# A change to a kernel

A Trainium2 kernel in raw Bass. Each change is traced through the code before it is run; then its result is given, and at the end why.

## The inputs

From the reference program:

~~~python
D_MODEL = 1024
BATCH = 1
SEQ = 256
DEPTH = 2
CTX_LEN = 256
GRID_W = 64
EPS = 1e-6
A_HEADS = 4
A_QK = 128
A_V = 256
A_WIDTH = A_HEADS * A_V
A_CHUNK = 64
F_BIAS_LO = 3.0
F_BIAS_HI = 6.0
B_HEADS = 8
B_QK = 64
B_V = 128
B_WIDTH = B_HEADS * B_V
B_QBLOCK = 128
ROPE_AXIS_DIM = B_QK // 2
ROPE_THETA = 10000.0
C_GROUPS = 4
C_GROUP_DIM = 256
C_WIDTH = C_GROUPS * C_GROUP_DIM
N_BRANCH = 3
COL_SIZES = (
    A_HEADS * A_QK, A_HEADS * A_QK, A_WIDTH, 4 * A_HEADS, A_WIDTH, A_WIDTH,
    B_HEADS * 2 * B_QK, B_HEADS * 2 * B_QK, B_WIDTH, B_WIDTH,
    C_WIDTH, C_WIDTH,
    N_BRANCH * D_MODEL,
)
D_IN = 2 * A_HEADS * A_QK + 3 * A_WIDTH + 4 * A_HEADS + 4 * B_HEADS * B_QK + 2 * B_WIDTH + 2 * C_WIDTH + N_BRANCH * D_MODEL
HEAD_DIM = 64
MEM_LEN = 256
Q_BLOCK = 128
NEG = -1e30
A_HEADS_2 = 8
A_KV_HEADS = 2
B_KV_HEADS = 2
B_WINDOW = 128
C_HEADS = 8
C_Q_RANK = 256
C_KV_RANK = 128
C_NOPE = 64
C_ROPE = 32
C_V = 64
D_HEADS = 8
D_WIN_R = 8
D_WIN_C = 16
X_HEADS = 4
def setup_inputs(seed=0):
    out = dict(first_inputs(seed))
    for name, value in second_inputs(seed + 1).items():
        if name != "x":
            out[name + "_2"] = value
    return out
def setup_inputs(seed=0):
    import zlib
    import numpy as np
    out = dict(_drawn_inputs(seed))
    spreads = {}
    factors = {'norm_w': 7.103,
     'a_norm_w': 8.0,
     'q_norm_w': 8.0,
     'k_norm_w': 8.0,
     'lambda_q1': 6.69,
     'lambda_k1': 5.162,
     'lambda_q2': 5.05,
     'lambda_k2': 6.487,
     'subln_w': 8.0,
     'g_mix_2': 3.146,
     'g_qa_2': 8.0,
     'g_ka_2': 8.0,
     'sink_b_2': 64.0,
     'g_cq_2': 8.0,
     'g_ckv_2': 8.0,
     'rpb_d_2': 4.803,
     'g_xq_2': 7.324,
     'g_mem_2': 4.435,
     'g_ffn_2': 3.16}
    for name, (base, spread) in spreads.items():
        noise = np.random.default_rng([zlib.crc32(name.encode()), seed]).standard_normal(out[name].shape)
        drawn = base * np.exp(spread * noise) if base else spread * noise
        out[name] = jnp.asarray(drawn.astype(out[name].dtype))
    for name, factor in factors.items():
        out[name] = (out[name] * factor).astype(out[name].dtype)
    return out
~~~

## The kernel

This version passes the check below. Parts that the changes do not touch are left out, as marked.

~~~python
import math
from contextlib import ExitStack
import numpy as np
import concourse.bass as bass
from concourse import mybir
F32 = mybir.dt.float32
F32R = mybir.dt.float32r
I32 = mybir.dt.int32
ALU = mybir.AluOpType
ACT = mybir.ActivationFunctionType
AX = mybir.AxisListType.X
EPS = 1e-6
# ... lines 13 to 22 left out
def plan_units():
    us = []
    def add(tag, parts, k0=0, kn=8, kind="conv"):
# ... lines 26 to 47 left out
    for l in range(2):
# ... lines 49 to 51 left out
        qk = lambda h: add("a_qk", [("w_in", l, r(128 * h, 128 * h + 128)),
# ... lines 53 to 143 left out
    def mark(self, *events, by=1):
        self.n += by
        for event in events:
            self.at[event] = self.n
        return self.sem, by
# ... lines 149 to 154 left out
    def wait_ge(self, signal, *events):
        if not self.real:
            return
        v = max(signal.at[event] for event in events)
        if self.seen.get(signal.name, 0) < v:
            self.seen[signal.name] = v
            self.x.wait_ge(signal.sem, v)
    def wait_own(self, signal):
        if self.real and signal.n and self.seen.get(signal.name, 0) < signal.n:
            self.seen[signal.name] = signal.n
            self.x.wait_ge(signal.sem, signal.n)
def program(nc, wpk, xin, memt, vec, tabs, tabs2, rpb, out):
    units = plan_units()
    place, seen_tags = {}, {}
    for u, (tag, kind, *_) in enumerate(units):
        place[tag, seen_tags.setdefault(tag, 0)] = u
# ... lines 171 to 178 left out
    with ctx:
        def sb(name, shape, dt=F32):
            return ctx.enter_context(nc.sbuf_tensor(name, shape, dt))
        def signal(name):
            return Signal(name, ctx.enter_context(nc.semaphore(name)))
        PS = ctx.enter_context(nc.psum_tensor("PS", [128, 8, 512], F32))
        X = sb("X", [128, 8, 512])
        HY = sb("HY", [128, 2, 8192], F32R)
        Y = sb("Y", [128, 8, 512])
# ... lines 188 to 192 left out
        TM = sb("TM", [128, 10 * 1024])
        TMG = sb("TMG", [128, 1536])
        rows = sb("rows", [128, 512])
        wtab = sb("wtab", [128, 512])
        colC = sb("colC", [128, 64])
        colS = sb("colS", [128, 64])
# ... lines 199 to 205 left out
        pe_step = signal("pe_step")
        hi_split = signal("hi_split")
        act_step = signal("act_step")
        lo_split = signal("lo_split")
        dve_step = signal("dve_step")
# ... lines 211 to 213 left out
        consts_in, rest_in, x_in, mem_in, memory_out, neg_out, bias_out, bias_in, result_out = (
# ... lines 215 to 221 left out
        ident, o1024, o64, o128, o256, one = (tab(n) for n in (128, 1, 2, 1, 4, 4))
        CS = tab(1536).rearrange("p (t c) -> p t c", t=2)
        rope1 = tab(512).rearrange("p (t c) -> p t c", t=2)
        perm1, mf, mb = tab(128), tab(128), tab(128)
# ... lines 226 to 230 left out
        def tm(off, shape):
            n = int(np.prod(shape))
            v = TM[:, off:off + n]
            if len(shape) == 2:
                v = v.rearrange("p (a b) -> p a b", a=shape[0])
            elif len(shape) == 3:
                v = v.rearrange("p (a b c) -> p a b c", a=shape[0], b=shape[1])
            return v
        def bank(b):
            return PS[:, b]
# ... lines 241 to 245 left out
        Yf = Y[:].rearrange("p k t -> p (k t)")
# ... lines 247 to 279 left out
        mem_sq = TMG[:, 512:1536].rearrange("p (a t) -> p a t", a=4)
# ... lines 281 to 285 left out
        BB = Y[:].rearrange("p (q a) (h r k) -> p q (a h) r k", q=2, h=2, r=4)
        def lay(l):
# ... lines 288 to 294 stand in the diff
        dirs = (slice(0, 4), slice(32, 36))
# ... lines 296 to 321 stand in the diff
        b_v = [tm(4608 + 1024 * i, [4, 2, 128]) for i in range(2)]
        b_z = [tm(6656 + 1024 * i, [4, 2, 128]) for i in range(2)]
        b_wt = [tm(8704 + 512 * i, [512]) for i in range(2)]
        b_yt = [x.rearrange("p (i c) -> p i c", i=4) for x in (tm(9728, [512]), TMG[:, 1024:1536])]
        b_p = TMG[:, 0:1024].rearrange("p (m k) -> p m k", m=2)
# ... lines 327 to 334 left out
        def b_chunk(l, n):
            p, c = divmod(n, B_PER[l])
            i0 = 2 * l
# ... lines 338 to 416 left out
        def written(s, n_heads):
            last = n_heads // 2
# ... lines 419 to 438 left out
        def tensor_program(P):
            free = {}
            def mm(o, l, r, start=True, stop=True):
                return P.x.matmul(o, l, r, start=start, stop=stop)
            def turned(o, i):
                p = i.shape[0]
                return P.x.transpose(o, i, ident[0:p, 0:p])
# ... lines 446 to 488 left out
            def spread(b, y, n, g, at_, *events):
                m = 128 // g
                for i in range(n // 128):
                    c = y[:, at_ + g * i:at_ + g * i + g]
                    for q in range(g):
                        t = mm(bank(b)[m * q:m * q + m, 128 * i:128 * i + 128], c[:, q:q + 1].to_broadcast([128, m]), ident)
                t.then_inc(*pe_step.mark(*events))
            def ada_unit(q):
# ... lines 497 to 500 left out
                    P.wait_ge(*row_copied(q - 1))
                elif q >= 2:
# ... lines 503 to 509 stand in the diff
                w = unit_view(first_slots[early[u]] if u in early else raw[:, ring_slot(u)], u)
                for k in range(8):
                    j = 32 * (k % 4)
                    t = mm(bank(ada_bank(q))[j:j + 32, 0:256], scv[:, k], w[:, k, 0:256], k < 4, k >= 4)
                t.then_inc(*pe_step.mark(("ada_row", q), ("unit", u)))
            def ada_turn(q):
# ... lines 516 to 518 left out
                if 15 <= q < 21:
                    P.wait_ge(*free[6])
# ... lines 521 to 524 left out
            def lam(l):
# ... lines 526 to 528 left out
                mm(bank(6)[:, 0:2], one[0:64, 0:1].to_broadcast([64, 128]), small[0:64, 0:2]).then_inc(*pe_step.mark(("lam", l)))
# ... lines 530 to 566 left out
            def branch_a(l):
                t0, N = lay(l)
                i0 = t0 // 128
# ... lines 570 to 577 left out
                def first_units(lag):
                    ug, uq = place["gate", l], place["a_qk", 4 * l]
                    if l:
                        keep(6, 2)
                    for k in range(8 + lag):
                        if k < 8:
                            chunk(bank(2), ug, 0, k, 0, 512, ("gate", l), ("unit", ug))
                        if k == lag and l == 0:
                            P.wait_ge(act_step, ("mem_v", 1))
# ... lines 587 to 596 stand in the diff
                    u = place["a_v", 4 * l + h]
                    o = a_v_bank(l, h, b)
                    if o == b:
                        P.wait_ge(act_step, (("a_q", "a_k")[b], l, h))
                    for i in range(2):
                        proj_k(bank(o)[:, 256 * i:256 * i + 256], u, H, ready, 8, 128 * (2 * b + i), ("a_v", l, h, b),
# ... lines 603 to 609 left out
                    v_half(0, b)
                def columns():
# ... lines 612 to 618 stand in the diff
                if l == 0:
                    columns()
                def o_gate(h):
                    u = place["a_o", 4 * l + h]
                    for c in range(2):
                        P.wait_ge(act_step, ("a_v", l, h, c))
                        proj_t(bank(c)[:, 0:N], u, 128 * c, 128, H, ready, 0, 8, t0, N, ("a_o", l, h, c), *([("unit", u)] if c else []))
                o_gate(0)
# ... lines 627 to 666 stand in the diff
            def outputs_turned(l, h):
                i0 = 2 * l
                P.wait_ge(act_step, ("a_hn", l, h))
                for c in range(2):
                    for i in range(i0, 4):
                        t = turned(bank(4 + c)[:, 128 * (i - i0):128 * (i - i0) + 128], a_h[:, i, 128 * c:128 * c + 128])
                    t.then_inc(*pe_step.mark(("a_yt", l, h, c)))
            def h_ready(l):
                return lambda k: (dve_step, ("H", l, k))
            def merge(l, br, last):
                t0, N = lay(l)
                def gate(u, c, j, *events):
                    if j >= 2:
                        P.wait_ge(act_step, ("m_gate", l, br, j - 2))
                    elif br == "a":
                        P.wait_ge(dve_step, ("a_z", l, 3, j))
                    else:
                        P.wait_ge(act_step, ("c_z", l, 3, j))
                    proj_t(bank(j % 2)[:, 0:N], u, c, 128, H, h_ready(l), 0, 8, t0, N, ("m_gate", l, br, j), *events)
                def value(u, c, j, *events):
# ... lines 687 to 693 stand in the diff
                    proj_t(bank(2 + j % 2)[:, 0:N], u, c, 128, YB, lambda k: ((dve_step if br == "a" else pool_step), ("YB", l, br, k)), 0, 8, t0, N,
                           ("m_value", l, br, j), *events)
                for j in range(8):
                    u = place["m_" + br, 8 * l + j]
                    if j == 0 and br == "a":
                        gate(u, 0, 0)
                        gate(u, 128, 1, ("unit", u))
                        last(3)
# ... lines 702 to 777 left out
            def slot_b(l, n):
                t0, N = lay(l)
                if pg := B_OUT[l].get(n):
                    P.wait_ge(dve_step, ("b_yo", l, *pg))
                    P.wait_ge(*free[6])
# ... lines 783 to 805 left out
                if pj := B_VALUES[l].get(n):
# ... lines 807 to 812 left out
                    for kb in range(nk // 128):
                        t = mm(bank(5)[:, 128 * i:128 * i + 128], b_wt[pj[1] % 2][:, 128 * kb:128 * kb + 128], b_v[pj[0] % 2][:, kb, a],
                               kb == 0, kb == nk // 128 - 1)
                    t.then_inc(*pe_step.mark(("b_pv", l, *pj)))
# ... lines 817 to 823 stand in the diff
                    keep(3, 5)
                P.wait_ge(*free[6])
                if l == 0:
                    for t_ in range(2):
                        for c, cols in enumerate((ident, perm1)):
                            mm(bank(6)[:, 128 * c + 64 * t_:128 * c + 64 * t_ + 64], rope1[0:64, c, 128 * t_:128 * t_ + 128],
# ... lines 830 to 835 left out
                for n in range(B_BASE[l]):
# ... lines 837 to 839 left out
                    if (a := B_QK[l].get(n % B_PER[l])) is not None:
                        for c, x in enumerate("qk"):
                            P.wait_ge(pool_step, ("b_ready", l, p, x, 1))
                            P.wait_ge(*free[6 + c])
# ... lines 844 to 848 left out
                    if half == 0:
                        if kind == "k":
                            P.wait_ge(*free[b])
# ... lines 852 to 1003 left out
            def heads(stage, n_heads, qf, kf, vf, ofun, first_s, first_t, ofree, need, between=None):
# ... lines 1005 to 1022 left out
                def denominators(p):
# ... lines 1024 to 1026 left out
                    for qt in range(2):
                        for h in (2 * p, 2 * p + 1):
# ... lines 1029 to 1031 left out
                            if qt:
                                t.then_inc(*pe_step.mark((stage, "den", h)))
# ... lines 1034 to 1041 left out
                def turns(p):
                    for h in (2 * p, 2 * p + 1):
                        P.wait_ge(act_step, (stage, "exp", h))
                        P.wait_ge(act_step, (stage, "wt", h - 2)) if p else first_t(h)
                        for kb in range(2):
                            for qt in range(2):
                                t = turned(bank(4 + h % 2)[:, 256 * kb + 128 * qt:256 * kb + 128 * qt + 128],
                                           SM[h % 4][:, qt, 128 * kb:128 * kb + 128])
                        t.then_inc(*pe_step.mark((stage, "wt", h)))
# ... lines 1051 to 1166 left out
            def latent_attention():
# ... lines 1168 to 1185 left out
                for i in range(4):
# ... lines 1187 to 1196 left out
                    if i == 1:
                        P.wait_ge(dve_step, "kr")
                        mm(bank(7)[64:96, 0:256], permc[64:96, 64:96], kr[64:96, 0]).then_inc(*pe_step.mark("kr_rot"))
# ... lines 1200 to 1372 left out
        def scalar_program(A):
            def act(o, i, f, *events, **kw):
                return A.x.activation(o, i, f, **kw).then_inc(*act_step.mark(*events))
# ... lines 1376 to 1398 left out
            def used(tag, j):
                convert(unit_after(place[tag, j]))
            def row(q):
                A.wait_ge(pe_step, ("ada_row", q))
# ... lines 1403 to 1415 left out
            def lam(l):
                if l:
                    A.wait_ge(dve_step, ("lam", l - 1))
                A.wait_ge(pe_step, ("lam", l))
                act(small[:, 2:4], bank(6)[:, 0:2], ACT.Exp, ("lam", l))
# ... lines 1421 to 1429 stand in the diff
                def v_half(h, b):
                    A.wait_ge(projected, ("a_v", l, h, b))
                    if h:
                        A.wait_ge(pe_step, ("a_out", l, h - 1, 3))
                    act(a_v[:, 2 * b:2 * b + 2, 0:256], v2(a_v_bank(l, h, b)), ACT.Copy, ("a_v", l, h, b))
                    if b:
                        used("a_v", 4 * l + h)
                A.wait_ge(projected, ("gate", l))
# ... lines 1438 to 1444 stand in the diff
                A.wait_own(act_step)
                act(a_g[:, 0], a_gt, ACT.Abs)
                A.wait_own(act_step)
                act(a_g[:, 0], a_g[:, 0], ACT.Exp, scale=-1.0)
# ... lines 1449 to 1455 stand in the diff
                    A.wait_ge(dve_step, ("a_cc", l))
                    for d in range(2):
                        act(a_cm[:, 4 * d:4 * d + 4, :], bank(7 - d)[:, 16:32].rearrange("p (j h) -> p j h", h=4), ACT.Exp,
                            ("a_cm", l), scale=-1.0)
# ... lines 1460 to 1464 left out
                def o_gate(h):
                    for c in range(2):
                        A.wait_ge(projected, ("a_o", l, h, c))
                        if h:
                            A.wait_ge(dve_step, ("a_y", l, h - 1, 1))
                        act(a_g[:, c, 0:N], bank(c)[:, 0:N], ACT.Tanh, ("a_o", l, h, c), scale=0.5)
# ... lines 1471 to 1513 stand in the diff
                    if l:
                        A.wait_ge(mem_in, "all")
                        if h >= 2:
                            A.wait_ge(dve_step, ("gmem", "squares", h - 1))
                        act(g_sq if h else g_sum, MT[:, 2 * h:2 * h + 2], ACT.Square, ("gmem", "square", h))
# ... lines 1519 to 1524 left out
            def merge(l, br, last):
# ... lines 1526 to 1537 left out
                def merged(ks):
# ... lines 1539 to 1577 left out
            def slot_b(l, n, chunk=None):
# ... lines 1579 to 1594 left out
                if pj := B_SCORES[l].get(n):
# ... lines 1596 to 1601 left out
                    for m in range(2):
                        act(b_p[:, m, 0:nk], bank(2 + m)[:, 0:nk], ACT.Exp, ("b_exp", l, *pj), bias=colS[:, 34 + m:35 + m],
                            scale=0.125, accum_out=colS[:, 36 + m:37 + m])
# ... lines 1605 to 1614 left out
            def chunk_b(l, n):
                p, kind, t_ = b_chunk(l, n)
                i = t_ // 2
                if t_ % 2:
                    A.wait_ge(projected, ("b_" + kind, l, p, t_))
                    src = bank(b_bank(l, kind, i))
                    if kind in "qk":
# ... lines 1622 to 1624 left out
                        else:
                            A.wait_ge(dve_step, ("YB", l, "a", 6))
                            A.wait_ge(pe_step, ("a_yt", l, 3, 1))
# ... lines 1628 to 1652 left out
            def branch_c(l):
# ... lines 1654 to 1667 left out
                def last(g):
# ... lines 1669 to 1761 left out
            def heads(stage, n_heads, masked, scale, sink, between):
                def first(h):
# ... lines 1764 to 1767 left out
                    for qt in range(2):
                        act(P_[:, qt], s[:, qt], ACT.Exp, (stage, "exp", h), bias=nb[:, qt:qt + 1],
                            scale=1.0 if masked(h) else scale(h, qt), accum_out=sm_[:, qt:qt + 1])
# ... lines 1771 to 1907 left out
            def second_block(l):
# ... lines 1909 to 1914 left out
                def queries(j):
                    A.wait_ge(projected, ("xq", l, j))
                    act(Q[:, 2 * j:2 * j + 2], v2(j), ACT.Copy, ("xq", l, j))
# ... lines 1918 to 1972 left out
            for k in range(8):
                A.wait_ge(x_in, "all")
# ... lines 1975 to 2015 left out
        def vector_program(D):
            def tt(o, a, b, op, *events):
                return D.x.tensor_tensor(o, a, b, op).then_inc(*dve_step.mark(*events))
            def ts(o, a, x1, x2, op0, op1, *events):
                if op1 is None:
                    return D.x.tensor_scalar(o, a, x1, None, op0).then_inc(*dve_step.mark(*events))
                return D.x.tensor_scalar(o, a, x1, x2, op0, op1).then_inc(*dve_step.mark(*events))
            def stt(o, a, s, b, op0, op1, *events):
                return D.x.scalar_tensor_tensor(out=o, in0=a, scalar=s, in1=b, op0=op0, op1=op1).then_inc(*dve_step.mark(*events))
            def cp(o, i, *events):
                return D.x.tensor_copy(o, i).then_inc(*dve_step.mark(*events))
# ... lines 2027 to 2034 left out
            def used(tag, j):
                convert(unit_after(place[tag, j]))
# ... lines 2037 to 2095 left out
            def ada_row(q):
                D.wait_ge(pe_step, ("ada_row", q))
# ... lines 2098 to 2107 left out
            def normalised(k):
                D.wait_ge(act_step, ("rs", 0))
                if k >= 4:
                    D.wait_ge(pe_step, ("ada_row", 0))
# ... lines 2112 to 2141 left out
            def branch_a(l):
                t0, N = lay(l)
                i0 = t0 // 128
# ... lines 2145 to 2153 left out
                D.x.memset(a_z[:, 1], 0.0).then_inc(*dve_step.mark())
# ... lines 2155 to 2166 left out
                if l == 0:
                    used("a_qk", 0)
                if l:
                    used_part("a_v", 4, 0)
                else:
                    used("a_v", 0)
                D.wait_ge(pe_step, ("a_cols", l))
                for d in range(2):
# ... lines 2175 to 2203 stand in the diff
                    D.wait_own(dve_step)
# ... lines 2205 to 2223 stand in the diff
                    root(colS[:, 28 + i0:32], colS[:, 20 + i0:24], colS[:, 24 + i0:28], ("a_root", l, h), eps=64 * EPS)
                    if h < 3:
                        used("a_qk", 4 * l + h + 1)
                        outputs(l, h)
                        if l == 0:
                            used("a_v", h + 1)
# ... lines 2230 to 2236 left out
            def outputs(l, h):
                t0, N = lay(l)
                for c in range(2):
                    D.wait_ge(pe_step, ("a_yt", l, h, c))
# ... lines 2241 to 2245 left out
            def merge(l, br):
                t0, N = lay(l)
                def value(j):
# ... lines 2249 to 2251 left out
                    if br == "a":
                        if l == 0 and j == 0:
                            D.wait_ge(neg_out, "all")
# ... lines 2255 to 2257 left out
                def merged(ks):
                    for k in ks:
                        D.wait_ge(act_step, ("merged", l, k))
# ... lines 2261 to 2312 left out
            def slot_b(l, n, chunk=None, unit=()):
                t0, N = lay(l)
                st = colS
                def shares(p, j):
                    nk, i = b_tile(l, j)[2], 36 + 4 * (b_group(l, p, j // 4) % 2) + j % 4
                    D.wait_ge(act_step, ("b_exp", l, p, j))
                    D.x.reciprocal(st[:, 38:39], st[:, 37:38]).then_inc(*dve_step.mark())
# ... lines 2320 to 2326 left out
                if pj := B_SCORES[l].get(n):
                    a, t_, nk = b_tile(l, pj[1])
                    D.wait_ge(pe_step, ("b_s", l, *pj))
                    D.x.reduce_max(st[:, 32:34], PS[:, 2:4, 0:nk], AX).then_inc(*dve_step.mark())
# ... lines 2331 to 2352 left out
            def chunk_b(l, n):
                p, kind, t_ = b_chunk(l, n)
                i, i0 = t_ // 2, l
                if t_ % 2:
                    src = bank(b_bank(l, kind, i))
# ... lines 2358 to 2494 left out
            def heads(stage, n_heads, scale, mask, sink, between=None):
                def first(h):
# ... lines 2497 to 2500 left out
                    src, sc_ = Sv, scale(h)
                    if mask(h) is not None:
# ... lines 2503 to 2505 left out
                        src, sc_ = P_, 1.0
                        D.wait_own(dve_step)
                    D.x.reduce_max(mx, src, AX).then_inc(*dve_step.mark())
# ... lines 2509 to 2520 left out
                def share(h):
# ... lines 2522 to 2528 left out
                    if h >= 4:
                        D.wait_ge(pe_step, (stage, "den", h - 4))
                    D.x.reciprocal(rc, sm_).then_inc(*dve_step.mark((stage, "rc", h)))
                def normed_out(i):
                    h = last_head(stage, i)
                    D.wait_ge(pe_step, (stage, "pv", h))
                    D.wait_ge(act_step, (stage, "den", i))
# ... lines 2536 to 2578 left out
            def resid(stage, tag, base, n_units, cols, name):
# ... lines 2580 to 2585 left out
                def squares_of(a, z):
                    for k in range(a, z):
                        squared(name, k)
# ... lines 2589 to 2674 left out
            def latent_attention():
# ... lines 2676 to 2683 left out
                D.x.reciprocal(eps8[:, 0:2], invsq).then_inc(*dve_step.mark())
# ... lines 2685 to 2726 left out
                D.wait_ge(bias_in, "all")
# ... lines 2728 to 2733 left out
            def second_block(l):
                if l == 0:
# ... lines 2736 to 2740 left out
                    D.x.reciprocal(invsq, invsq).then_inc(*dve_step.mark())
# ... lines 2742 to 2759 left out
                def scaled(j):
                    D.wait_ge(act_step, ("gu_low", l, j))
                    if j >= 4:
                        D.wait_ge(pool_step, ("mid", l, j - 4))
                    tt(g_of(j), gu_banks(j)[:, :, 0:256], low_sums[j % 2], ALU.add, ("gu_sum", l, j))
                    D.wait_ge(act_step, ("rs", f"gffn{l}"))
                    D.wait_own(dve_step)
                    tt(g_of(j), g_of(j), rs2x2, ALU.mult, ("gu_in", l, j))
# ... lines 2768 to 2839 left out
            D.wait_ge(act_step, ("scaled", 7))
            for k in range(0, 8, 2):
                tt(n_x[:, k:k + 2], X2[:, k:k + 2], bank(6)[:, 0:256].unsqueeze(1).to_broadcast([128, 2, 256]), ALU.mult, ("out", k + 1))
        def pool_program(G):
            def tt(o, a, b, op, *events):
                return G.x.tensor_tensor(o, a, b, op).then_inc(*pool_step.mark(*events))
# ... lines 2846 to 2862 left out
            def branch_b(l):
                G.wait_ge(rest_in, "all")
# ... lines 2865 to 2947 left out
            G.wait_ge(act_step, ("ada_row", NADA - 1))
# ... lines 2949 to 2957 left out
        def sync_program(S):
# ... lines 2959 to 2973 left out
            def bias(i):
                if i < 8:
                    S.x.dma_start(bass.AP(tensor=scratch.tensor, offset=scratch.offset + 8 * 4096 + 64 * i,
                                          ap=[[4097, 49], [512, 8], [1, 16]]),
                                  bass.AP(tensor=rpb.tensor, offset=rpb.offset + (i + 3) * 31 + 7,
                                          ap=[[0, 49], [465, 8], [1, 16]])).then_inc(*bias_out.mark("all", by=16))
# ... lines 2980 to 2987 left out
            S.x.dma_start(ident, tabs[:, 0:128]).then_inc(*consts_in.mark("first", by=16))
            S.x.dma_start(MEM, memt.rearrange("(k p) t -> p k t", p=128)).then_inc(*mem_in.mark("head", by=16))
            for u in range(len(units)):
                load(u)
                if u == place["mem_k", 1]:
                    S.x.dma_start(X[:], xin.rearrange("(k p) t -> p k t", p=128)).then_inc(*x_in.mark("all", by=16))
                if u == place["a_v", 0]:
# ... lines 2995 to 2997 left out
                    S.x.dma_start(memory_d, MEM).then_inc(*memory_out.mark("all", by=16))
                    S.wait_ge(memory_out, "all")
                    S.x.dma_start(T[:, 140:140 + NT1 - 768], tabs[:, 768:NT1]).then_inc(*rest_in.mark("all", by=16))
# ... lines 3001 to 3004 left out
                if u in bias_after:
                    S.wait_ge(neg_out, "all")
                    bias(bias_after.index(u))
                if u == place["a_qk", 5]:
                    S.wait_ge(dve_step, ("H", 1, 7))
                    S.x.dma_start(MT, memt.rearrange("(k p) t -> p k t", p=128)).then_inc(*mem_in.mark("all", by=16))
# ... lines 3011 to 3016 left out
                if u == place["ab_out", 1]:
                    S.wait_ge(dve_step, ("merged", 1, 7))
                    S.wait_ge(act_step, ("merged", 1, 7))
                    S.wait_ge(bias_out, "all")
                    for qt in range(2):
                        for i in range(2):
                            rr = 2 * qt + i
                            S.x.dma_start(BB[64 * i:64 * i + 64, qt], scratch[:, :, 4 - rr:8 - rr, :]).then_inc(*bias_in.mark("all", by=16))
            for k in range(0, 8, 2):
                S.wait_ge(dve_step, ("out", k + 1))
                S.x.dma_start(out.rearrange("(k p) t -> p k t", p=128)[:, k:k + 2], n_x[:, k:k + 2]).then_inc(*result_out.mark("all", by=16))
            S.wait_ge(result_out, "all")
# ... lines 3029 to 3090 left out
        P = np.zeros((128, 128))
# ... lines 3092 to 3115 left out
def kernel(**inputs):
# ... lines 3117 to 3121 left out
    for at, src in ((0, 0), (32, 8), (64, 4), (96, 12)):
        wg[:, :, at:at + 4] = ins["w_in"][:, :, 2048 + src:2052 + src]
        bif[:, at:at + 4] = ins["b_if"][:, src:src + 4]
    rows = []
# ... lines 3126 to 3129 left out
    src = dict(ins, w_gate=wg, w_out_ab_p=ins["w_out_ab_2"][:, rows])
# ... lines 3131 to 3175 left out
~~~

## The check

Each version is built for the chip and then run in the instruction-level simulator with its race detector on. The run must end, and the outputs must be finite and agree with the reference within bounds. A version can fail by a data race, a semaphore race, a deadlock, NaN or inf, wrong values, a read of memory that it has not written, or a refusal by the build. The simulator fills memory that was never written with NaN and refuses most reads of bytes that still belong to an earlier tile.

## Change 1, to the kernel above

~~~diff
--- before.py
+++ after.py
@@ -288,7 +288,7 @@
             t0 = 0 if l == 0 else 256
             return t0, 512 - t0
         GROUPS = ((0, 0), (1, 256))
-        a_qk, a_v, a_f, a_b = tm(0, [2, 512]), tm(1024, [4, 257]), tm(2052, [4, 512]), tm(4100, [4, 512])
+        a_qk, a_v, a_f, a_b = tm(0, [2, 512]), tm(1024, [4, 256]), tm(2052, [4, 512]), tm(4100, [4, 512])
         a_dirs = (a_f, a_b)
         a_g, a_z, a_h, a_rr = tm(6148, [2, 512]), tm(7172, [2, 512]), tm(8196, [4, 256]), tm(8196, [2, 512])
         a_gt, a_junk = TMG[:, 0:512], TMG[:, 512:768]
@@ -296,26 +296,31 @@
         a_i = [a_gt[p] for p in dirs]
         a_fg = [a_z[p, 0] for p in dirs]
         a_zero = [a_z[p, 1] for p in dirs]
-        a_r = [rows[p] for p in dirs]
+        a_c = [rows[p] for p in dirs]
         a_m = [a_g[p, 0] for p in dirs]
-        a_c = [a_rr[p, 1] for p in dirs]
+        a_r = [a_rr[p, 1] for p in dirs]
         a_bs = [a_rr[p, 0] for p in dirs]
         a_cc = colC[:, 0:32]
         a_cm = colC[:, 32:64].rearrange("p (j h) -> p j h", h=4)
-        a_spans = ({0: ((128, 512),), 1: ((256, 512),), 2: ((384, 512),), 3: ()},
-                   {0: ((256, 512),), 1: ((0, 128), (256, 512)), 2: (), 3: ((256, 384),)})
-        a_valid = ({0: ((0, 512),), 1: ((128, 512),), 2: ((256, 512),), 3: ((384, 512),)},
-                   {0: ((0, 128), (256, 512)), 1: ((0, 512),), 2: ((256, 384),), 3: ((256, 512),)})
-        a_keys = ([[0], [0, 1], [0, 1, 2], [0, 1, 2, 3]], [[0, 1], [1], [0, 1, 2, 3], [0, 1, 3]])
-        def a_banks(l, i):
-            b = 2 + 2 * ((i - 2 * l) % 3)
-            return PS[:, b:b + 2]
+        a_spans = ({0: (), 1: ((0, 128),), 2: ((0, 256),), 3: ((0, 384),)},
+                   {0: ((128, 256),), 1: (), 2: ((0, 256), (384, 512)), 3: ((0, 256),)})
+        a_valid = ({i: (0, 128 * i + 128) for i in range(4)}, {0: (0, 256), 1: (128, 256), 2: (0, 512), 3: (0, 512)})
+        a_masks = (mb, mf)
+        a_diagonals = [TM[:, o:o + 2560].rearrange("p (i c) -> p i c", c=640)[:, :, 0:128] for o in (2052, 4100)]
+        a_w = (a_b[:, 0, 0:256], a_f[:, 1, 0:256], a_b[:, 2], a_f[:, 3])
+        a_den = colS[:, 8:16].rearrange("p (d i) -> p d i", d=2)
+        def a_keys(i):
+            return 256 if i < 2 else 512
+        def a_turn_bank(i):
+            return bank(4)[:, 256 * i:256 * i + 256] if i < 2 else bank(4 + i)
+        def a_wt(i):
+            return Yf[:, 512 * i:512 * i + a_keys(i)]
+        def a_out_bank(i):
+            return bank(2 + i // 2)[:, 256 * (i % 2):256 * (i % 2) + 256]
         def a_v_bank(l, h, b):
             return 4 if l and h == b == 0 else b
-        def a_col(d, j, h):
-            return a_cc[:, 16 * d + 4 * j + h:16 * d + 4 * j + h + 1]
-        def a_lo(j, t0):
-            return max(t0, 256 if j >= 2 else 0)
+        def a_col(d, i, h):
+            return a_cc[:, 16 * d + 4 * i + h:16 * d + 4 * i + h + 1]
         b_qn = [tm(1024 * c, [4, 256]) for c in range(2)]
         b_m2 = tm(2048, [2, 256])
         b_qt = [tm(2560 + 1024 * a, [2, 512]) for a in range(2)]
@@ -503,7 +508,7 @@
                     P.wait_ge(*row_copied(q - 2))
                 if q == 8:
                     P.wait_ge(*row_copied(7))
-                    P.wait_ge(dve_step, ("a_h", 0, 3, 3))
+                    P.wait_ge(act_step, ("a_wt", 0, 3, 3))
                 if q >= 16:
                     P.wait_ge(*free[7])
                     free[7] = row_copied(q)
@@ -587,10 +592,12 @@
                         if k >= lag:
                             chunk(bank(0)[:, 0:N], uq, 0, k - lag, t0, N, ("a_q", l, 0))
                             chunk(bank(1), uq, 128, k - lag, 0, 512, ("a_k", l, 0), ("unit", uq))
-                def qk_unit(h):
+                def queries(h):
                     u = place["a_qk", 4 * l + h]
                     P.wait_ge(dve_step, ("a_z", l, h - 1, 0))
                     proj_t(bank(0)[:, 0:N], u, 0, 128, H, ready, 0, 8, t0, N, ("a_q", l, h))
+                def keys(h):
+                    u = place["a_qk", 4 * l + h]
                     P.wait_ge(dve_step, ("a_z", l, h - 1, 1))
                     proj_t(bank(1), u, 128, 128, H, ready, 0, 8, 0, 512, ("a_k", l, h), ("unit", u))
                 def v_half(h, b):
@@ -612,7 +619,7 @@
                     P.wait_ge(dve_step, ("a_rc", l))
                     for d in range(2):
                         for j in range(4):
-                            for q, src in enumerate((a_c[d], a_m[d])):
+                            for q, src in enumerate((a_r[d], a_m[d])):
                                 t = P.x.transpose(bank(7 - d)[:, 16 * q + 4 * j:16 * q + 4 * j + 4], src[:, 128 * j:128 * j + 128],
                                                   ident[dirs[d], dirs[d]])
                     t.then_inc(*pe_step.mark(("a_cols", l)))
@@ -627,40 +634,59 @@
                 if l:
                     keep(5, 4)
                     columns()
+                def turns(h):
+                    for i in range(i0, 4):
+                        P.wait_ge(dve_step, ("a_w", l, h, i))
+                        for k in range(0, a_keys(i), 128):
+                            t = turned(a_turn_bank(i)[:, k:k + 128], a_w[i][:, k:k + 128])
+                        t.then_inc(*pe_step.mark(("a_turned", l, h, i)))
+                def outs(h):
+                    P.wait_ge(act_step, ("a_v", l, h, 1))
+                    for i in range(i0, 4):
+                        P.wait_ge(act_step, ("a_wt", l, h, i))
+                        last = a_keys(i) // 128 - 1
+                        for j in range(last + 1):
+                            t = mm(a_out_bank(i), a_wt(i)[:, 128 * j:128 * j + 128], a_v[:, j], j == 0, j == last)
+                        t.then_inc(*pe_step.mark(("a_out", l, h, i)))
                 for h in range(4):
                     if h:
-                        P.wait_ge(dve_step, ("a_h", l, h - 1, 3))
+                        P.wait_ge(act_step, ("a_hn", l, h - 1))
                     for d in range(2):
-                        t = mm(bank(2 + d)[:, t0:512], ident[dirs[d], 32 * d + h:32 * d + h + 1].to_broadcast([4, 128]), a_r[d][:, t0:512])
+                        t = mm(bank(2 + d), ident[dirs[d], 32 * d + h:32 * d + h + 1].to_broadcast([4, 128]), a_c[d])
                     t.then_inc(*pe_step.mark(("a_pick", l, h)))
                     P.wait_ge(act_step, ("a_k", l, h))
                     if h:
                         P.wait_ge(dve_step, ("a_y", l, h - 1, 1))
                     else:
                         P.wait_ge(act_step, ("a_cm", l))
-                    for j in range(4):
-                        lo = a_lo(j, t0)
-                        mm(bank(4 + j)[:, lo:512], a_qk[:, 1, 128 * j:128 * j + 128], a_qk[:, 0, lo:512]).then_inc(
-                            *pe_step.mark(("a_s", l, h, j)))
+                    for i in range(i0, 4):
+                        n = a_keys(i)
+                        mm(bank(4 + i)[:, 0:n], a_qk[:, 0, 128 * i:128 * i + 128], a_qk[:, 1, 0:n]).then_inc(
+                            *pe_step.mark(("a_s", l, h, i)))
                     if h:
                         o_gate(h)
                     u = place["a_z", 4 * l + h]
                     for c in range(2):
                         P.wait_ge(act_step, ("a_o", l, h, c))
                         proj_t(bank(c)[:, 0:N], u, 128 * c, 128, H, ready, 0, 8, t0, N, ("a_z", l, h, c), *([("unit", u)] if c else []))
-                    P.wait_ge(dve_step, ("a_at", l, h))
-                    P.wait_ge(act_step, ("a_exp", l, h))
-                    P.wait_ge(act_step, ("a_v", l, h, 1))
-                    for i in range(i0, 4):
-                        if i - i0 == 3:
-                            P.wait_ge(dve_step, ("a_h", l, h, i0))
-                        for d in range(2):
-                            js = a_keys[d][i]
-                            for j in js:
-                                t = mm(a_banks(l, i)[:, d, 0:257], a_dirs[d][:, j, 128 * i:128 * i + 128], a_v[:, j], j == js[0], j == js[-1])
-                        t.then_inc(*pe_step.mark(("a_out", l, h, i)))
+                        if h and c == 0:
+                            turns(h)
+                    if h:
+                        outs(h)
+                        if h < 3:
+                            queries(h + 1)
+                            keys(h + 1)
+                    elif l == 0:
+                        turns(0)
+                        queries(1)
+                        outs(0)
+                        keys(1)
+                    else:
+                        queries(1)
+                        turns(0)
+                        keys(1)
+                        outs(0)
                     if h < 3:
-                        qk_unit(h + 1)
                         v_half(h + 1, 0)
                         outputs_turned(l, h)
                         v_half(h + 1, 1)
@@ -687,7 +713,7 @@
                     if j >= 2:
                         P.wait_ge(dve_step, ("m_value", l, br, j - 2))
                     elif br == "a":
-                        P.wait_ge(dve_step, ("a_h", l, 3, 3))
+                        P.wait_ge(act_step, ("a_hn", l, 3))
                     else:
                         P.wait_ge(act_step, ("c_uc", l, 3, 0))
                         P.wait_ge(dve_step, ("c_uc", l, 3, 1))
@@ -817,7 +843,7 @@
             def branch_b(l):
                 t0, N = lay(l)
                 free[6] = (dve_step, ("ada", 14)) if l == 0 else (dve_step, ("mem", 7))
-                free[7] = (dve_step, ("ada_row", 15)) if l == 0 else (dve_step, ("a_h", l, 3, 3))
+                free[7] = (dve_step, ("ada_row", 15)) if l == 0 else (act_step, ("a_wt", l, 3, 3))
                 P.wait_ge(rest_in, "all")
                 P.wait_ge(dve_step, ("a_y", l, 3, 1))
                 if l == 0:
@@ -1421,9 +1447,10 @@
             def branch_a(l):
                 t0, N = lay(l)
                 act(small[:, 57:58], one[:, 0:1], ACT.Ln)
-                def qk(h):
+                def queries(h):
                     A.wait_ge(projected, ("a_q", l, h))
                     act(a_qk[:, 0, t0:512], bank(0)[:, 0:N], ACT.Copy, ("a_q", l, h))
+                def keys(h):
                     A.wait_ge(projected, ("a_k", l, h))
                     act(a_qk[:, 1], bank(1), ACT.Copy, ("a_k", l, h), scale=128.0 ** -0.5)
                     used("a_qk", 4 * l + h)
@@ -1438,7 +1465,8 @@
                 if l:
                     A.wait_ge(pool_step, ("m_sum", l - 1, "c", 7))
                     used("gate", l)
-                    qk(0)
+                    queries(0)
+                    keys(0)
                 act(a_gt, bank(2), ACT.Identity, ("a_gt", l), bias=vcol(f"bif{l}"))
                 if l == 0:
                     used("gate", l)
@@ -1449,7 +1477,8 @@
                 A.wait_own(act_step)
                 act(a_g[:, 0], a_g[:, 0], ACT.Ln, ("a_ln", l), bias=1.0)
                 if l == 0:
-                    qk(0)
+                    queries(0)
+                    keys(0)
                 v_half(0, 0)
                 v_half(0, 1)
                 def columns():
@@ -1471,43 +1500,72 @@
                 if l:
                     columns()
                 o_gate(0)
+                def turned_weights(h):
+                    if l:
+                        A.wait_ge(dve_step, ("merged", l - 1, 7))
+                    else:
+                        A.wait_ge(neg_out, "all")
+                    for i in range(t0 // 128, 4):
+                        A.wait_ge(pe_step, ("a_turned", l, h, i))
+                        if h:
+                            A.wait_ge(pe_step, ("a_out", l, h - 1, i))
+                        act(a_wt(i), a_turn_bank(i), ACT.Copy, ("a_wt", l, h, i))
+                def squares_of(h):
+                    for i in range(t0 // 128, 4):
+                        A.wait_ge(pe_step, ("a_out", l, h, i))
+                        act(a_junk, a_out_bank(i), ACT.Square, ("a_sq", l, h), scale=0.5, accum_out=colS[:, 24 + i:25 + i])
+                def scaled(h):
+                    A.wait_ge(dve_step, ("a_root", l, h))
+                    if h:
+                        A.wait_ge(pe_step, ("a_yt", l, h - 1, 1))
+                    for i in range(t0 // 128, 4):
+                        act(a_h[:, i], a_out_bank(i), ACT.Copy, ("a_hn", l, h), scale=colS[:, 28 + i:29 + i])
                 for h in range(4):
+                    if h == 0:
+                        used("a_o", 4 * l)
                     A.wait_ge(pe_step, ("a_pick", l, h))
                     A.wait_ge(dve_step, ("a_cc", l))
                     if h:
-                        A.wait_ge(pe_step, ("a_out", l, h - 1, 3))
+                        A.wait_ge(pe_step, ("a_turned", l, h - 1, 3))
                     for d in range(2):
+                        for i in range(t0 // 128, 4):
+                            for a, z in a_spans[d][i]:
+                                act(a_dirs[d][:, i, a:z], bank(2 + d)[:, a:z], ACT.Exp, ("a_ex", l, h, d, i), bias=a_col(d, i, h))
                         A.wait_ge(dve_step, ("a_diag", l, h, d))
-                        for j in range(4):
-                            for a, z in a_spans[d][j]:
-                                a = max(a, t0)
-                                if z > a:
-                                    act(a_dirs[d][:, j, a:z], bank(2 + d)[:, a:z], ACT.Exp, ("a_ex", l, h, d, j), bias=a_col(d, j, h))
-                        for j in range(t0 // 128, 4):
-                            a0 = 128 * j
-                            act(a_dirs[d][:, j, a0:a0 + 128], a_dirs[d][:, j, a0:a0 + 128], ACT.Exp, ("a_ex", l, h, d, j), ("a_exp", l, h))
+                        x = a_diagonals[d][:, t0 // 128:4]
+                        act(x, x, ACT.Exp, *[("a_ex", l, h, d, i) for i in range(t0 // 128, 4)])
                     if h:
                         o_gate(h)
-                    used("a_o", 4 * l + h)
+                        used("a_o", 4 * l + h)
                     for c in range(2):
                         A.wait_ge(projected, ("a_z", l, h, c))
                         if h:
                             A.wait_ge(dve_step, ("YB", l, "a", 2 * h - 2))
                         act(a_z[:, c, 0:N], bank(c)[:, 0:N], ACT.Tanh, ("a_zt", l, h, c), scale=0.5)
-                    used("a_z", 4 * l + h)
-                    for i in range(t0 // 128, 4):
-                        A.wait_ge(dve_step, ("a_rd", l, h, i))
-                        if h:
-                            A.wait_ge(pe_step, ("a_yt", l, h - 1, 1))
-                        act(a_h[:, i], a_banks(l, i)[:, 0, 0:256], ACT.Copy, ("a_hf", l, h, i), scale=colS[:, 8 + 2 * i:9 + 2 * i])
-                        A.wait_ge(dve_step, ("a_h", l, h, i))
-                        A.wait_own(act_step)
-                        act(a_junk, a_h[:, i], ACT.Square, ("a_sq", l, h), scale=0.5, accum_out=colS[:, 24 + i:25 + i])
-                    A.wait_ge(dve_step, ("a_root", l, h))
-                    for i in range(t0 // 128, 4):
-                        act(a_h[:, i], a_h[:, i], ACT.Copy, ("a_hn", l, h), scale=colS[:, 28 + i:29 + i])
+                        if h and c == 0:
+                            turned_weights(h)
+                    if h:
+                        used("a_z", 4 * l + h)
+                        squares_of(h)
+                        scaled(h)
+                        if h < 3:
+                            queries(h + 1)
+                            keys(h + 1)
+                    elif l == 0:
+                        turned_weights(0)
+                        used("a_z", 0)
+                        queries(1)
+                        squares_of(0)
+                        scaled(0)
+                        keys(1)
+                    else:
+                        used("a_z", 4)
+                        queries(1)
+                        turned_weights(0)
+                        keys(1)
+                        squares_of(0)
+                        scaled(0)
                     if h < 3:
-                        qk(h + 1)
                         v_half(h + 1, 0)
                         outputs_high(l, h)
                         v_half(h + 1, 1)
@@ -2175,29 +2233,47 @@
                     cp(a_cc[:, 16 * d:16 * d + 16], bank(7 - d)[:, 0:16], ("a_cc", l))
                 D.wait_ge(rest_in, "all")
                 D.wait_own(dve_step)
-                D.x.memset(a_v[:, :, 256:257], 1.0).then_inc(*dve_step.mark())
+                D.x.memset(a_b[:, 3, 256:384], 0.0).then_inc(*dve_step.mark())
                 for h in range(4):
                     if h:
-                        D.wait_ge(pe_step, ("a_out", l, h - 1, 3))
+                        D.wait_ge(pe_step, ("a_turned", l, h - 1, 3))
                     D.wait_ge(pe_step, ("a_pick", l, h))
                     for d in range(2):
-                        for j in range(i0, 4):
-                            a0 = 128 * j
-                            stt(a_dirs[d][:, j, a0:a0 + 128], bank(2 + d)[:, a0:a0 + 128], a_col(d, j, h), (mf, mb)[d],
+                        for i in range(i0, 4):
+                            a0 = 128 * i
+                            stt(a_dirs[d][:, i, a0:a0 + 128], bank(2 + d)[:, a0:a0 + 128], a_col(d, i, h), a_masks[d],
                                 ALU.add, ALU.add, ("a_diag", l, h, d))
                     if l and h:
                         used("a_v", 4 + h)
                     elif l:
                         used_part("a_v", 4, 1)
-                    for j in range(4):
-                        D.wait_ge(pe_step, ("a_s", l, h, j))
-                        for d in range(2):
-                            for a, z in a_valid[d][j]:
-                                a = max(a, t0)
-                                if z > a:
-                                    D.wait_ge(act_step, ("a_ex", l, h, d, j))
-                                    tt(a_dirs[d][:, j, a:z], bank(4 + j)[:, a:z], a_dirs[d][:, j, a:z], ALU.mult, ("a_at", l, h))
-                    used("a_o", 4 * l + h)
+                    if h == 0:
+                        used("a_o", 4 * l)
+                    for d in range(2):
+                        for i in range(i0, 4):
+                            a, z = a_valid[d][i]
+                            D.wait_ge(pe_step, ("a_s", l, h, i))
+                            D.wait_ge(act_step, ("a_ex", l, h, d, i))
+                            D.x.tensor_tensor_reduce(out=a_dirs[d][:, i, a:z], in0=bank(4 + i)[:, a:z], in1=a_dirs[d][:, i, a:z], scale=1.0,
+                                                     scalar=0.0, op0=ALU.mult, op1=ALU.add, accum_out=a_den[:, d, i:i + 1]).then_inc(*dve_step.mark())
+                    den = a_den[:, :, i0:4]
+                    D.wait_own(dve_step)
+                    stt(den, den, -1.0, den, ALU.mult, ALU.max)
+                    D.wait_own(dve_step)
+                    tt(den, den, a_cm.rearrange("p (d i) h -> p d i h", d=2)[:, :, i0:4, h], ALU.max)
+                    D.wait_own(dve_step)
+                    D.x.reciprocal(den, den).then_inc(*dve_step.mark())
+                    D.wait_own(dve_step)
+                    for i in range(i0, 4):
+                        d = 1 - i % 2
+                        ts(a_w[i], a_w[i], a_den[:, d, i:i + 1], None, ALU.mult, None)
+                    D.wait_own(dve_step)
+                    for i in range(i0, 4):
+                        d = i % 2
+                        a, z = a_valid[d][i]
+                        stt(a_w[i][:, a:z], a_dirs[d][:, i, a:z], a_den[:, d, i:i + 1], a_w[i][:, a:z], ALU.mult, ALU.add, ("a_w", l, h, i))
+                    if h:
+                        used("a_o", 4 * l + h)
                     for c in range(2):
                         D.wait_ge(act_step, ("a_zt", l, h, c))
                         stt(a_z[:, c, 0:N], a_z[:, c, 0:N], 1.0, bank(c)[:, 0:N], ALU.add, ALU.mult, ("a_z", l, h, c))
@@ -2205,19 +2281,6 @@
                     stt(a_g[:, :, 0:N], a_g[:, :, 0:N], 1.0, a_z[:, :, 0:N], ALU.add, ALU.mult)
                     if l:
                         used("a_z", 4 * l + h)
-                    for i in range(i0, 4):
-                        den = colS[:, 8 + 2 * i:10 + 2 * i]
-                        D.wait_ge(pe_step, ("a_out", l, h, i))
-                        cp(den, a_banks(l, i)[:, :, 256])
-                        D.wait_own(dve_step)
-                        stt(den, den, -1.0, den, ALU.mult, ALU.max)
-                        D.wait_own(dve_step)
-                        tt(den, den, a_cm.rearrange("p (d i) h -> p d i h", d=2)[:, :, i, h], ALU.max)
-                        D.wait_own(dve_step)
-                        D.x.reciprocal(den, den).then_inc(*dve_step.mark(("a_rd", l, h, i)))
-                        D.wait_ge(act_step, ("a_hf", l, h, i))
-                        D.wait_own(dve_step)
-                        stt(a_h[:, i], a_banks(l, i)[:, 1, 0:256], den[:, 1:2], a_h[:, i], ALU.mult, ALU.add, ("a_h", l, h, i))
                     if l == 0:
                         used("a_z", 4 * l + h)
                     D.wait_ge(act_step, ("a_sq", l, h))
~~~

### Trace

1. The diff in order.
- Layout: `a_v` loses its 257th column. `a_c` and `a_r` swap places (`rows` and `a_rr[p, 1]`). `a_spans`, `a_valid` and `a_masks` are recast with queries on partitions. New names are `a_diagonals`, `a_w`, `a_den` (colS 8:16), `a_turn_bank`, `a_wt` (in Y) and `a_out_bank`.
- PE waits: ada q == 8 and `free[7]` wait on `a_wt`; merge waits on `a_hn`.
- PE heads: `qk_unit` is split, `columns` transposes `a_r`, the pick uses `a_c` on banks 2 and 3, scores go query-major into banks 4..7, and `turns` and `outs` are added.
- ACT: span Exp moves before the `a_diag` wait, one Exp covers all diagonals, and `turned_weights`, `squares_of` and `scaled` are added.
- DVE: memset of `a_b[:, 3, 256:384]`, `tensor_tensor_reduce`, and weights joined in SBUF; the `a_rd`/`a_hf`/`a_h` block goes.

2. Extents. `a_v` ends at 1024+1024 = 2048, `a_f` spans 2052..4100 and `a_b` 4100..6148. `a_diagonals[1]` views 4100..6660, but its last taken run is 4100+1920 to 4100+2048 = 6148, so it stays inside `a_b`. Step 640 is 512+128, the block diagonal. In bounds.

3. Are the masks and key sets still right? Old backward keys were [0,1], [1], [0,1,2,3], [0,1,3]. New d=1: i=0 has diagonal 0:128 plus span 128:256; i=1 only its diagonal; i=2 0:256, 256:384, 384:512; i=3 0:256 and 384:512. For i=3 `a_valid` is (0, 512), so 256:384 must hold a value: `D.x.memset(a_b[:, 3, 256:384], 0.0)` writes it. Later heads multiply zero by finite scores, and `a_w[3]` lies in `a_f`, so the zero stays. The swapped masks suit the transposed layout. The memset precedes the reduce because DVE waits `a_ex`, whose ACT producer waited the later `a_diag` count.

4. Does the name swap break a row? `a_r` now sits at 8196+512, under `a_h`, and only `columns` reads it, before any `a_h` write. `a_c` is picked for all four heads and sits in `rows`, which no printed later line overwrites. The lines computing both are left out; they go by name. `a_c` was formerly transposed over all four blocks, so its full 512 columns exist. Whether `a_r` is filled over 0:256 at l=1 stands in left-out lines.

5. Denominator. The reduce sums products into `a_den[:, d, i]`, which equals the old ones-column. `wait_own` follows, then the absolute value, the max with `a_cm[:, d, i, h]`, and the reciprocal, each fenced. Then `a_w[i]` is scaled with d = 1 - i%2: i=0 gives `a_b`, i=1 `a_f`, i=2 `a_b`, i=3 `a_f`, matching the tuple. The other direction is added over its valid range: (0,128), (128,256), (0,384), (0,512). The arithmetic agrees. The reduce has one PSUM input and one SBUF input, which the Trainium skill's PSUM page allows on VectorE.

6. Could the reordered streams lock? At l=0, h=0, PE runs a_z, turns(0), queries(1), outs(0), keys(1). ACT runs a_zt, turned_weights, used a_z, queries(1), squares, scaled, keys(1). DVE runs a_w, a_z, the join, used a_z, then waits `a_sq`. Each wait names something earlier on its producer. At l=1 PE runs queries(1), turns(0), keys(1), outs(0), and ACT takes the same order. At h=1..3, `turns(h)` sits after a_z c=0, and DVE's a_w needs only a_s and a_ex. No cycle shows; where `neg_out` is issued is left out.

7. Is Y free for `a_wt`? ACT waits `neg_out` at l=0 and `("merged", l - 1, 7)` at l=1, and from h=1 also `("a_out", l, h - 1, i)`. The later Y write in merge follows a PE event behind the outs. Ordered as far as printed.

8. Head turnover. Pick for h waits `a_hn(h-1)`, so banks 2 and 3 have been read. Scores into 4..7 follow PE's own waits on `a_wt(h-1, i)` and `a_y(h-1, 1)`. DVE and ACT rewrite the weights only after `a_turned(h-1, 3)`. This turnover closes.

9. Do ACT and DVE meet in banks 2 and 3? The old ACT loop had `A.wait_ge(dve_step, ("a_diag", l, h, d))` before any span Exp. Now both engines start from the same `a_pick`. DVE's `stt(a_dirs[d][:, i, a0:a0 + 128], bank(2 + d)[:, a0:a0 + 128], ...)` reads bank 2, while ACT's `act(..., bank(2 + d)[:, a:z], ACT.Exp, ...)` for d=0, i=1 reads bank 2 columns 0:128. The a_diag wait comes only after the spans. Waits on `a_cc` and `a_turned` order neither against the other. The Trainium skill's PSUM page states that two different engines in one bank and quadrant collide, reads against reads included. The base code's wait on `a_cc` before reading `bank(7 - d)[:, 16:32]` is the kind of order removed here.

10. Same question for bank 4 at l=0. `a_turn_bank(0)` is `bank(4)[:, 0:256]` and `a_turn_bank(1)` is `bank(4)[:, 256:512]`. After i=0's transposes PE signals `a_turned(0, 0, 0)`, then waits only `("a_w", l, h, 1)` before writing the upper half. ACT, released by that signal, runs `act(a_wt(0), a_turn_bank(0), ...)`. DVE's a_w(1) does not depend on ACT's copy. PE writing and ACT reading bank 4 on all quadrants are unordered.

11. Banks 2 and 3 in `outs`: a_out_bank(0) and (1) are halves of bank 2, and 2 and 3 halves of bank 3. PE signals `a_out(l, h, 0)` and waits only `a_wt(1)` before writing bank 2's other half. At h=0 ACT has finished all copies before squares, so PE goes straight on while `squares_of` reads `a_out_bank(0)`. At l=1 the same happens in bank 3 with i=2 and i=3. Bytes are disjoint and the first group is closed, so accumulation is unharmed, but the bank access is unordered. The old `a_banks` gave each live i its own pair and waited `("a_h", l, h, i0)` before reuse.

12. Smaller points. `a_junk` is rewritten by consecutive ACT Squares without `wait_own`; the skill gives ScalarE a strict FIFO queue and nothing reads a_junk in the printed lines. `scaled` waits `a_root` and `a_yt(h-1, 1)`, which cover colS 28:32 and `a_h`.

13. Weighing: values and the wait graph look sound. Three same-bank pairs of different engines lack order: ACT against DVE in banks 2 and 3 (met first, at the first head), PE against ACT in bank 4, and PE against ACT in the out banks. All touch disjoint bytes, so a detector judging by bytes alone would let them through; one judging by bank would stop the run. The forecast is a PSUM bank conflict, held with moderate confidence.

Verdict before the run: it fails with a data race (chance of passing: 45 in 100).

### Result

The version failed with a data race.

~~~text
PsumBankConflict: PSUM bank conflict (core 0): Activation READ(PS) and the earlier DVE READ(PS) both use PSUM bank 2, partitions 0-31, and nothing orders them: the earlier instruction is DVE instruction #130 and engine Activation is only synchronized with DVE instructions through #125.
Prior Instruction I-19622 : DVE TensorScalarPtr out=[dt.float32@TM_set+3972:[[10240, 128], [1, 128]]] in=[dt.float32@PS_set+1408:[[4096, 128], [1, 128]], dt.float32@colC_set+12:[[64, 128], [1, 1]], dt.float32@T_set+2444:[[2572, 128], [1, 128]]] op0=AluOpType.add reverse0=False op1=AluOpType.add reverse1=False apply_transpose=False is_tensor_scalar_addr=False is_scalar_tensor_tensor=True is_tensor_tensor_scan=False negate_second_output=False  update:S[dve_step]++1
Current Instruction I-16413 : ACT Activation wait:S[pe_step]>=24 out=[dt.float32@TM_set+2564:[[10240, 128], [1, 128]]] in=[dt.float32@PS_set+1024:[[4096, 128], [1, 128]], dt.float32@colC_set+4:[[64, 128], [1, 1]], 1, 0] func=ActivationFunctionType.Exp  update:S[act_step]++1
~~~

## Trying a fix

Step 9 found it: the Activation read I-16413, columns 0:128 of bank 2, is a span Exp synchronized through DVE #125, while I-19622, DVE #130, reads columns 384:512. The `a_diag` wait must precede the spans. Steps 10 and 11 name the same slip in bank 4 and the output banks.

~~~diff
--- before.py
+++ after.py
@@ -313,5 +313,5 @@
             return 256 if i < 2 else 512
         def a_turn_bank(i):
-            return bank(4)[:, 256 * i:256 * i + 256] if i < 2 else bank(4 + i)
+            return bank(4 + i)[:, 0:a_keys(i)]
         def a_wt(i):
             return Yf[:, 512 * i:512 * i + a_keys(i)]
@@ -1513,5 +1513,5 @@
                 def squares_of(h):
                     for i in range(t0 // 128, 4):
-                        A.wait_ge(pe_step, ("a_out", l, h, i))
+                        A.wait_ge(pe_step, ("a_out", l, h, i | 1))
                         act(a_junk, a_out_bank(i), ACT.Square, ("a_sq", l, h), scale=0.5, accum_out=colS[:, 24 + i:25 + i])
                 def scaled(h):
@@ -1529,8 +1529,8 @@
                         A.wait_ge(pe_step, ("a_turned", l, h - 1, 3))
                     for d in range(2):
+                        A.wait_ge(dve_step, ("a_diag", l, h, d))
                         for i in range(t0 // 128, 4):
                             for a, z in a_spans[d][i]:
                                 act(a_dirs[d][:, i, a:z], bank(2 + d)[:, a:z], ACT.Exp, ("a_ex", l, h, d, i), bias=a_col(d, i, h))
-                        A.wait_ge(dve_step, ("a_diag", l, h, d))
                         x = a_diagonals[d][:, t0 // 128:4]
                         act(x, x, ACT.Exp, *[("a_ex", l, h, d, i) for i in range(t0 // 128, 4)])
~~~

`a_diag` orders DVE before ACT in banks 2 and 3. Bank 5, whose scores DVE has consumed before `a_w`, takes the second turned block, and `i | 1` waits until both outputs of a bank exist. PE never waits for these squares inside `outs`, so no cycle appears. The consecutive writes of `a_junk` and the left-out producers of `a_r` and `a_c` remain risks, but smaller ones than the three cured pairs. Chance of passing: 77 in 100.

The patched version failed with a data race.

~~~text
RaceCondition: Single-core race (core 0)
WRITE(TMG) without proper synchronization with prior op WRITE(TMG) which is Activation instruction #109, but this WRITE is only synchronized with Activation instructions through #103.
Prior Instruction I-16443 : ACT Activation wait:S[pe_step]>=34 out=[dt.float32@TMG_set+512:[[1536, 128], [1, 256]], dt.float32@colS_set+24:[[64, 128], [1, 1]]] in=[dt.float32@PS_set+1024:[[4096, 128], [1, 256]], 0, 0.5, 0] func=ActivationFunctionType.Square  update:S[act_step]++1
Current Instruction I-16444 : ACT Activation out=[dt.float32@TMG_set+512:[[1536, 128], [1, 256]], dt.float32@colS_set+25:[[64, 128], [1, 1]]] in=[dt.float32@PS_set+1280:[[4096, 128], [1, 256]], 0, 0.5, 0] func=ActivationFunctionType.Square  update:S[act_step]++1
~~~

### A second try, on top of the first

The first try's bank conflict in bank 2 is gone, and a second fault that it hid now shows. I-16443 is the Activation Square for i = 0, at `bank(2)[:, 0:256]` with `colS` 24; I-16444 is the Square for i = 1, at offset 1280 with `colS` 25. Both write `a_junk`, TMG 512:768. The message gives the earlier one as Activation #109 and the later one's synchronization as only through #103. The removed loop called `A.wait_own(act_step)` before every Square; `squares_of` lost that line, and step 12 excused it because nothing reads `a_junk`. Queue order does not replace completion for the two writes. With `i | 1`, the second Square also has no new PE wait. A repair can wait for the previous Square before each next one, and that wait belongs inside the loop.

~~~diff
--- before.py
+++ after.py
@@ -1514,4 +1514,5 @@
                     for i in range(t0 // 128, 4):
                         A.wait_ge(pe_step, ("a_out", l, h, i | 1))
+                        A.wait_own(act_step)
                         act(a_junk, a_out_bank(i), ACT.Square, ("a_sq", l, h), scale=0.5, accum_out=colS[:, 24 + i:25 + i])
                 def scaled(h):
~~~

`A.wait_own(act_step)` orders every Square after all earlier ACT work counted on `act_step`, so each `a_junk` write is complete before the next. It waits only on already issued ACT instructions and can close no cycle. Other repeated writes, to `a_h` and `a_wt`, are ordered through PE by `a_yt` and `a_out`. Later heads and l = 1 have not been reached in the run and hold the remaining risk. Chance of passing: 77 in 100.

The patched version passed the check.

The run confirms that the patched version passes the check; it was not run on a chip. The patch cures the reported faults. The moves to bank 5 and `i | 1` were not tested alone, so steps 10 and 11 are not proven by it. It gives up ACT's spans beside DVE's diagonals of the same bank, and squares beside the second output of a bank. The wait before the first Square is more than `a_junk` needs. No printed line reads `a_junk`, so there the added wait answers the race detector, and no value in those lines turns on it.

## Why change 1 failed

Two engines in one PSUM bank and quadrant must be ordered, reads against reads included, as the Trainium skill's PSUM page has it. Before the change, ACT awaited `a_diag` ahead of the spans. On a chip, where the two reads meet in time, that page measures wrong data with status 1004.

The second rule is the check's: of two writes of ACT to the same bytes, the first must be known to be complete before the second, even where nothing reads them. The old loop's `A.wait_own(act_step)` supplied that.

The trace in hindsight. The forecast was right. Step 9 decided it. One clause of step 13 is false: "All touch disjoint bytes". The reported pair is disjoint, but ACT's d=0 span for i=2 reads columns 0:256, which overlap the diagonals at 0:128 and 128:256. The first result settles that the checker judges by bank, with reads counted. Step 12 named the lost `wait_own` and passed it as harmless, and the second run stopped there. Steps 10 and 11 were never reported: the first run stopped before them, and both tries already carried their repairs. Steps 4, 6 and 7 leaned partly on left-out lines, and the patched version passed with those lines as they are.

To carry over. When a wait is moved down past reads in an engine's stream, or dropped with a loop, check what else it ordered: a PSUM bank that another engine reads or writes, even if both only read, or a scratch tile that the same engine writes again.
